# Attention's weights-times-v: the three split products over the meta keys stacked in one 80-row contraction

A Trainium2 kernel in raw Bass, reviewed for correctness before it was run.

## The reference

~~~python
import math
import jax, jax.numpy as jnp
from jax import lax
import numpy as np
D_MODEL = 1024
BATCH = 1
SEQ = 512
DEPTH = 4
CHUNK = 64
N_META = 16
N_MIXERS = 3
N_POOL_LAYERS = (DEPTH + 2) // 3
N_DIFF_LAYERS = (DEPTH + 1) // 3
N_CONV_LAYERS = DEPTH // 3
POOL_WINDOWS = (2, 4, 8, 16)
POOL_GROUP = D_MODEL // len(POOL_WINDOWS)
DA_HEADS = 8
DA_HEAD_DIM = D_MODEL // (2 * DA_HEADS)
Q_BLOCK = 128
REL_BUCKETS = 32
REL_MAX_DIST = 128
CONV_WIDTH = 31
FFN_HIDDEN = ((8 * D_MODEL + 3 * 256 - 1) // (3 * 256)) * 256
RMS_EPS = 1e-6
LN_EPS = 1e-5
SUBLN_EPS = 1e-5
kernel_name = 'hybrid_pool_diffattn_conformer_trunk'
def rmsnorm(x, g, eps=RMS_EPS):
    xf = x.astype(jnp.float32)
    y = xf * lax.rsqrt(jnp.mean(xf * xf, axis=-1, keepdims=True) + eps)
    return (y * g.astype(jnp.float32)).astype(x.dtype)
def layernorm(x, g, b, eps=LN_EPS):
    xf = x.astype(jnp.float32)
    mu = jnp.mean(xf, axis=-1, keepdims=True)
    var = jnp.mean(jnp.square(xf - mu), axis=-1, keepdims=True)
    y = (xf - mu) * lax.rsqrt(var + eps)
    return (y * g.astype(jnp.float32) + b.astype(jnp.float32)).astype(x.dtype)
def chunk_id(pos):
    return jnp.where(pos < N_META, 0, 1 + (pos - N_META) // CHUNK)
def t5_bucket(rel):
    half = REL_BUCKETS // 2
    max_exact = half // 2
    offset = jnp.where(rel > 0, half, 0)
    n = jnp.abs(rel)
    log_ratio = jnp.log(jnp.maximum(n, 1).astype(jnp.float32) / max_exact) / math.log(REL_MAX_DIST / max_exact)
    large = jnp.minimum(max_exact + (log_ratio * (half - max_exact)).astype(jnp.int32), half - 1)
    return offset + jnp.where(n < max_exact, n, large)
def trailing_mean(xg, win):
    L = xg.shape[1]
    cs0 = jnp.pad(jnp.cumsum(xg.astype(jnp.float32), axis=1), ((0, 0), (1, 0), (0, 0)))
    lagged = jnp.pad(cs0, ((0, 0), (win, 0), (0, 0)))[:, 1:L + 1]
    count = jnp.minimum(jnp.arange(1, L + 1), win).astype(jnp.float32)[None, :, None]
    return (cs0[:, 1:] - lagged) / count
def pool_mixer(h, w, b, scale):
    B_, L, _ = h.shape
    groups = []
    for g, win in enumerate(POOL_WINDOWS):
        hg = h[..., g * POOL_GROUP:(g + 1) * POOL_GROUP]
        groups.append(trailing_mean(hg, win).astype(h.dtype) - hg)
    pooled = jnp.stack(groups, axis=2)
    mixed = jnp.einsum('blgc,gcd->blgd', pooled, w).reshape(B_, L, D_MODEL)
    return (mixed + b) * scale
def diff_attention(h, w_qkv, w_o, lq1, lk1, lq2, lk2, subln_g, rel_bias_table, lam_init):
    B_, L, _ = h.shape
    q, k, v = jnp.split(h @ w_qkv, 3, axis=-1)
    Lp = -(-L // Q_BLOCK) * Q_BLOCK
    pad = ((0, 0), (0, Lp - L), (0, 0))
    q = jnp.pad(q, pad).reshape(B_, Lp, DA_HEADS, 2, DA_HEAD_DIM)
    k = jnp.pad(k, pad).reshape(B_, Lp, DA_HEADS, 2, DA_HEAD_DIM)
    v = jnp.pad(v, pad).reshape(B_, Lp, DA_HEADS, 2 * DA_HEAD_DIM)
    f32 = jnp.float32
    lam = (jnp.exp(jnp.sum(lq1.astype(f32) * lk1.astype(f32)))
           - jnp.exp(jnp.sum(lq2.astype(f32) * lk2.astype(f32))) + lam_init)
    key_pos = jnp.arange(Lp, dtype=jnp.int32)
    key_chunk = chunk_id(key_pos)
    n_blk = Lp // Q_BLOCK
    qb = q.reshape(B_, n_blk, Q_BLOCK, DA_HEADS, 2, DA_HEAD_DIM).transpose(1, 0, 2, 3, 4, 5)
    scale = DA_HEAD_DIM ** -0.5
    def one_block(args):
        qi, blk = args
        q_pos = blk * Q_BLOCK + jnp.arange(Q_BLOCK, dtype=jnp.int32)
        s = jnp.einsum('bqhcd,bkhcd->bhcqk', qi, k).astype(f32) * scale
        bias = rel_bias_table.astype(f32)[t5_bucket(key_pos[None, :] - q_pos[:, None])]
        s = s + bias.transpose(2, 0, 1)[None, :, None]
        mask = key_chunk[None, :] <= chunk_id(q_pos)[:, None]
        p = jax.nn.softmax(jnp.where(mask, s, -jnp.inf), axis=-1)
        wts = p[:, :, 0] - lam * p[:, :, 1]
        return jnp.einsum('bhqk,bkhe->bqhe', wts.astype(v.dtype), v)
    o = lax.map(one_block, (qb, jnp.arange(n_blk, dtype=jnp.int32)))
    o = o.transpose(1, 0, 2, 3, 4).reshape(B_, Lp, DA_HEADS, 2 * DA_HEAD_DIM)[:, :L]
    o = rmsnorm(o, subln_g, SUBLN_EPS) * (1.0 - lam_init)
    return o.reshape(B_, L, D_MODEL) @ w_o
def conformer_conv(h, w_in, b_in, dw_w, dw_b, ln_g, ln_b, w_out, b_out):
    a, gate = jnp.split(h @ w_in + b_in, 2, axis=-1)
    u = a * jax.nn.sigmoid(gate)
    u = jnp.pad(u, ((0, 0), (CONV_WIDTH - 1, 0), (0, 0)))
    u = lax.conv_general_dilated(u, dw_w[:, None, :], window_strides=(1,), padding='VALID',
                                 dimension_numbers=('NWC', 'WIO', 'NWC'),
                                 feature_group_count=D_MODEL) + dw_b
    u = jax.nn.silu(layernorm(u, ln_g, ln_b))
    return u @ w_out + b_out
def swiglu_ffn(h, w_gate, w_up, w_down):
    return (jax.nn.silu(h @ w_gate) * (h @ w_up)) @ w_down
def _normal(k, shape, scale):
    return jax.random.normal(k, shape, jnp.float32) * scale
def setup_inputs(seed: int = 0) -> dict:
    key = jax.random.key(seed)
    ks = jax.random.split(key, 32)
    D, F = D_MODEL, FFN_HIDDEN
    return {
        'x': _normal(ks[0], (BATCH, SEQ, D), 1.0),
        'meta_tokens': _normal(ks[1], (N_META, D), 1.0),
        'norm_mix_g': 1.0 + _normal(ks[2], (DEPTH, D), 0.05),
        'norm_ffn_g': 1.0 + _normal(ks[3], (DEPTH, D), 0.05),
        'final_norm_g': 1.0 + _normal(ks[4], (D,), 0.05),
        'rel_bias_table': _normal(ks[5], (REL_BUCKETS, DA_HEADS), 0.5),
        'pool_w': _normal(ks[6], (N_POOL_LAYERS, len(POOL_WINDOWS), POOL_GROUP, POOL_GROUP), POOL_GROUP ** -0.5),
        'pool_b': _normal(ks[7], (N_POOL_LAYERS, D), 0.02),
        'pool_scale': 0.5 + _normal(ks[8], (N_POOL_LAYERS, D), 0.05),
        'attn_w_qkv': _normal(ks[9], (N_DIFF_LAYERS, D, 3 * D), D ** -0.5),
        'attn_w_o': _normal(ks[10], (N_DIFF_LAYERS, D, D), D ** -0.5),
        'attn_lambda_q1': _normal(ks[11], (N_DIFF_LAYERS, DA_HEAD_DIM), 0.1),
        'attn_lambda_k1': _normal(ks[12], (N_DIFF_LAYERS, DA_HEAD_DIM), 0.1),
        'attn_lambda_q2': _normal(ks[13], (N_DIFF_LAYERS, DA_HEAD_DIM), 0.1),
        'attn_lambda_k2': _normal(ks[14], (N_DIFF_LAYERS, DA_HEAD_DIM), 0.1),
        'attn_subln_g': 1.0 + _normal(ks[15], (N_DIFF_LAYERS, 2 * DA_HEAD_DIM), 0.05),
        'conv_w_in': _normal(ks[16], (N_CONV_LAYERS, D, 2 * D), D ** -0.5),
        'conv_b_in': _normal(ks[17], (N_CONV_LAYERS, 2 * D), 0.02),
        'conv_dw_w': _normal(ks[18], (N_CONV_LAYERS, CONV_WIDTH, D), CONV_WIDTH ** -0.5),
        'conv_dw_b': _normal(ks[19], (N_CONV_LAYERS, D), 0.02),
        'conv_ln_g': 1.0 + _normal(ks[20], (N_CONV_LAYERS, D), 0.05),
        'conv_ln_b': _normal(ks[21], (N_CONV_LAYERS, D), 0.02),
        'conv_w_out': _normal(ks[22], (N_CONV_LAYERS, D, D), D ** -0.5),
        'conv_b_out': _normal(ks[23], (N_CONV_LAYERS, D), 0.02),
        'ffn_w_gate': _normal(ks[24], (DEPTH, D, F), D ** -0.5),
        'ffn_w_up': _normal(ks[25], (DEPTH, D, F), D ** -0.5),
        'ffn_w_down': _normal(ks[26], (DEPTH, F, D), F ** -0.5),
    }
def reference(x, meta_tokens, norm_mix_g, norm_ffn_g, final_norm_g, rel_bias_table,
              pool_w, pool_b, pool_scale,
              attn_w_qkv, attn_w_o, attn_lambda_q1, attn_lambda_k1, attn_lambda_q2, attn_lambda_k2, attn_subln_g,
              conv_w_in, conv_b_in, conv_dw_w, conv_dw_b, conv_ln_g, conv_ln_b, conv_w_out, conv_b_out,
              ffn_w_gate, ffn_w_up, ffn_w_down):
    B_ = x.shape[0]
    meta = jnp.broadcast_to(meta_tokens[None].astype(x.dtype), (B_, N_META, D_MODEL))
    h = jnp.concatenate([meta, x], axis=1)
    for i in range(DEPTH):
        mixer, j = i % N_MIXERS, i // N_MIXERS
        y = rmsnorm(h, norm_mix_g[i])
        if mixer == 0:
            y = pool_mixer(y, pool_w[j], pool_b[j], pool_scale[j])
        elif mixer == 1:
            lam_init = 0.8 - 0.6 * math.exp(-0.3 * i)
            y = diff_attention(y, attn_w_qkv[j], attn_w_o[j], attn_lambda_q1[j], attn_lambda_k1[j],
                               attn_lambda_q2[j], attn_lambda_k2[j], attn_subln_g[j], rel_bias_table, lam_init)
        else:
            y = conformer_conv(y, conv_w_in[j], conv_b_in[j], conv_dw_w[j], conv_dw_b[j],
                               conv_ln_g[j], conv_ln_b[j], conv_w_out[j], conv_b_out[j])
        h = h + y
        h = h + swiglu_ffn(rmsnorm(h, norm_ffn_g[i]), ffn_w_gate[i], ffn_w_up[i], ffn_w_down[i])
    return rmsnorm(h[:, N_META:], final_norm_g)
_drawn_inputs = setup_inputs
def setup_inputs(seed=0):
    import zlib
    import numpy as np
    out = dict(_drawn_inputs(seed))
    spreads = {}
    factors = {'conv_b_in': 6.062, 'conv_dw_b': 3.624, 'conv_ln_b': 6.416, 'conv_b_out': 4.35}
    for name, (base, spread) in spreads.items():
        noise = np.random.default_rng([zlib.crc32(name.encode()), seed]).standard_normal(out[name].shape)
        drawn = base * np.exp(spread * noise) if base else spread * noise
        out[name] = __import__('jax').numpy.asarray(drawn.astype(out[name].dtype))
    for name, factor in factors.items():
        out[name] = (out[name] * factor).astype(out[name].dtype)
    return out
~~~

## The kernel before

This version passed the check below.

Parts that the change does not touch are left out, as marked.

~~~python
import math
from contextlib import ExitStack
import numpy as np
import concourse.bass as bass
from concourse import mybir
F32 = mybir.dt.float32
F32R = mybir.dt.float32r
I32 = mybir.dt.int32
ALU = mybir.AluOpType
ACT = mybir.ActivationFunctionType
ds = bass.ds
P = 128
D = 1024
SEQ = 512
META = 16
TOK = META + SEQ
HALF = TOK // 2
NB = D // P
PAIRS = NB // 2
NF = 2816 // P
HEADS = 8
HEAD_DIM = 64
BUCKETS = 32
MAX_DIST = 128
CHUNK = 64
TAPS = 31
TENSOR_TAPS = 15
LAST_TAPS = 20
UPAD = TAPS - 1
GROUP = P // 2
PLANE = 1 + (UPAD + TOK) // 2
WINDOWS = (2, 4, 8, 16)
EDGE = max(WINDOWS)
CUT = 2 * P
OVER = CUT - EDGE + 1
TILES = 5
LAST = 32
TILE_STARTS = (0, P, OVER, OVER + P, TOK - LAST)
TILE_ROWS = (P, P, P, TOK - LAST - OVER - P, LAST)
WIDE = TOK - CUT
BAND0 = TILE_STARTS[-1] - CUT
BAND_N = P + EDGE
FIRST0 = BAND0 + CUT - OVER + WIDE
LOW0 = FIRST0 + CUT
BANDS = LOW0 + EDGE
QT = SEQ // P
RMS_EPS, LN_EPS, SUBLN_EPS = 1e-6, 1e-5, 1e-5
LAM_INIT = 0.8 - 0.6 * math.exp(-0.3 * 1)
SLOT = 1024
SLOTS = 4
HEAD_F = 4
MID_PARTS = 3
LAST_PAIRS = 3
FFN_PAIRS = 2 * MID_PARTS + LAST_PAIRS
LAST_F = 2 * LAST_PAIRS
PRODUCTS = 7
SUB = SLOT // 2
(B11, B21, B22, T3, T1, T4, T2) = range(PRODUCTS)
SPILL = 512 - HALF - META
MASKED = -1e30
LOWEST = -3e38
RSQRT_SEED = 0x5F3759DF
CUBIC = math.sqrt(0.375)
DVE_TILES = 2
LN_SINGLE = 4
LN_SUMS = tuple(range(LN_SINGLE)) + tuple(range(LN_SINGLE, NB, 2))
REL0 = -(TOK - 1)
REL_N = P - REL0
REL_PITCH = 656
BIAS0 = META + 3 * P
(ROW_MIX, ROW_FFN, ROW_POOL_B, ROW_POOL_S, ROW_CONV_IN, ROW_DW, ROW_DWB, ROW_LNG, ROW_LNB,
 ROW_CONV_OUT, ROW_SUBLN) = 0, 4, 8, 10, 12, 14, 45, 46, 47, 48, 49
ROWS = 50
(R_POOL0, R_FFN0, R_ATTN, R_FFN1, R_CONV, R_LN, R_FFN2, R_POOL3, R_FFN3) = range(9)
SUMS_OF_ROWS = (R_POOL0,)
SUMS_OF_PAIRS = (R_LN,)
SUMS_OF_SQUARES = (R_FFN0, R_FFN2, R_FFN3)
(H_IN, H_POOL0, H_FFN0, H_ATTN, H_FFN1, H_CONV, H_FFN2, H_POOL3) = range(8)
(Y_POOL0, Y_FFN0, Y_ATTN, Y_FFN1, Y_CONV, Y_FFN2, Y_POOL3, Y_FFN3) = range(8)
SPREADS = (R_FFN0, R_ATTN, R_FFN1, R_CONV, R_LN, R_FFN2, R_FFN3)
# ... lines 81 to 120 left out
class Placer:
    def __init__(self, nc, offset, end):
        self.nc, self.offset, self.end = nc, offset, end
    def __call__(self, name, shape, dt=F32):
        tensor = self.nc.alloc_sbuf_tensor_at(name, shape, dt, offset=self.offset)
        self.offset += -(-4 * int(np.prod(shape[1:])) // 32) * 32
        assert self.offset <= self.end, (name, self.offset - self.end)
        return tensor
class Memory:
    def __init__(self, nc, ctx):
# ... lines 131 to 133 left out
        ctx.enter_context(nc.sbuf_tensor("arena", [P, words], F32))
# ... lines 135 to 190 left out
        self.up4 = new("up4", [P, 4, HALF])
        new = Placer(nc, keep, end)
        self.bias = new("bias", [P, HEADS * TOK])
        self.bias_cur = new("bias_cur", [P, TOK])
        self.q = new("q", [P, TOK])
        self.k = new("k", [P, TOK])
        self.v = new("v", [P, TOK])
        self.q_hi = new("q_hi", [P, TOK], F32R)
        self.q_lo = new("q_lo", [P, TOK], F32R)
        self.k_hi = new("k_hi", [P, TOK], F32R)
        self.k_lo = new("k_lo", [P, TOK], F32R)
        self.v_hi = new("v_hi", [P, 5, P], F32R)
        self.v_lo = new("v_lo", [P, 5, P], F32R)
        self.wt_hi = new("wt_hi", [P, QT - 1, QT * P], F32R)
        self.wt_lo = new("wt_lo", [P, QT - 1, QT * P], F32R)
        self.wtm_hi = new("wtm_hi", [META, 5, P], F32R)
        self.wtm_lo = new("wtm_lo", [META, 5, P], F32R)
        self.scores = new("scores", [P, 2, TOK])
        self.weights0 = new("weights0", [P, TOK])
        self.weights1 = new("weights1", [P, TOK])
        self.weights_meta = new("weights_meta", [P, P])
        self.o_raw = new("o_raw", [P, TOK])
        self.o_sq = self.sumsq
        self.o_diag = self.square
        row_maxima = new("row_maxima", [P, 8])
        self.row_max, self.row_max1, self.neg_max = (row_maxima[:, 2 * n:2 * n + 2] for n in range(3))
        row_sums = new("row_sums", [P, 16])
        self.row_sum, self.row_eps = row_sums[:, 0:10], row_sums[:, 10:15]
        self.row_ratio = row_maxima[:, 6:7]
        self.o_x = new("o_x", [P, 5])
        self.o_r = new("o_r", [P, 5])
        self.o_t = new("o_t", [P, 5])
# ... lines 223 to 388 left out
def trunk(nc, a, out):
# ... lines 390 to 392 left out
    with ctx:
        m = Memory(nc, ctx)
        s = Semaphores(lambda name: ctx.enter_context(nc.semaphore(name)))
        x_in = [ctx.enter_context(nc.semaphore(f"x_in{i}")) for i in range(TILES)]
        raw_in = [ctx.enter_context(nc.semaphore(f"raw_in{i}")) for i in range(SLOTS)]
        ps = ctx.enter_context(nc.psum_tensor("ps", [P, 8, 512], F32))
        rel_once = nc.dram_tensor("rel_once", [HEADS, REL_PITCH], F32, kind="Internal").ap()
        bands_dram = nc.dram_tensor("bands_scratch", [P, 4, BANDS], F32, kind="Internal").ap()
        rel_dram = nc.dram_tensor("rel_scratch", [HEADS, P, REL_PITCH], F32, kind="Internal").ap()
        def vec_col(row, block):
            return m.vec[:, ds(block * ROWS + row, 1)]
        def blk(t, d, t0=0, n=TOK):
# ... lines 405 to 676 left out
        def _(pe):
# ... lines 678 to 845 left out
            def out_layer(name, hn, x_hi, x_lo, split, per_round, ready, ready0, entry, t0=0, half=HALF):
                tile0 = first[name]
                per = per_round * len(split)
                def round_of(i, head):
                    for g in range(per_round):
# ... lines 851 to 856 left out
                        for c, n in enumerate(split):
                            t = tile0 + g * len(split) + c
                            pe.wait_ge(s.lo_ready, i * per + (t + 1))
                            for kk in range(n):
# ... lines 861 to 864 left out
                                k += 1
                            mm.then_inc(s.tile_used, 1)
                round_of(0, True)
                with pe.Fori(1, NB // per_round) as i:
                    round_of(i, False)
            def conv_out():
                tile0 = first["conv_out"]
                def part(g, k):
                    mm = chunk(2 * (g % 4), HALF, (tile0 + g) % SLOTS, k * P, operand(m.cv_hi, k, 0, HALF),
                               operand(m.cv_lo, k, 0, HALF), k == 0, k == NB - 1)
                    if k == NB - 1:
                        mm.then_inc(s.tile_used, 1)
                for g in range(4):
                    pe.wait_ge(s.lo_ready, tile0 + g + 1)
# ... lines 879 to 889 left out
            def ffn(layer, r, yn, hn, t0=0, half=HALF, pooled=None):
# ... lines 891 to 930 left out
                def part(i, j):
                    t = part0 + 4 * j
                    def block_of(d, k0, k1):
# ... lines 934 to 936 left out
                        if k1 == 4 and d % 2 == 1:
                            mm.then_inc(s.tile_used, 1)
                    mats = 2 * pair_of(layer, 2 * j)
                    for d in range(4):
# ... lines 941 to 963 left out
                def down():
                    done = pair_of(layer, FFN_PAIRS)
                    def block_of(d, k0, k1):
# ... lines 967 to 969 left out
                        if k1 == LAST_F:
                            mm.then_inc(s.tile_used, 1)
                    pe.wait_ge(s.mixed, done - 1)
                    for d in range(2):
# ... lines 974 to 1034 left out
            def project(h, par, c, k0, k1):
# ... lines 1036 to 1044 left out
                for k in range(k0, k1):
# ... lines 1046 to 1053 left out
                    if kk == (7 if c < 2 else 3):
                        mm.then_inc(s.tile_used, 1)
            def score(h, par, j):
                wait(pe, s.scores_read, h * 5 + j)
# ... lines 1058 to 1061 left out
                        for c in range(2):
                            rows = slice(c * HEAD_DIM, (c + 1) * HEAD_DIM)
                            mm = pe.matmul(ps[:, (4, proj_banks(par, 1))[part] + c, col:col + k1 - k0], q[rows, q0:q0 + P],
                                           k[rows, k0:k1], start=n == 0, stop=n == 2)
                mm.then_inc(s.scores_done, 1)
            def turn_weights(h, tiles_j):
                for n, j in enumerate(tiles_j):
                    w = (m.weights0, m.weights1)[j % 2]
                    pe.wait_ge(s.weights_ready, h * 5 + (j + 1))
                    for i in range(j + 1):
                        col = (i * len(tiles_j) + n) * P
                        pe.transpose(ps[:, 7, col:col + P], w[:, META + i * P:META + (i + 1) * P], m.ident[:, :])
                    mm = pe.transpose(ps[:, 6, n * P:(n + 1) * P], w[:, 0:P], m.ident[:, :])
                return mm
            def weights_times_v(h):
                parts = [(0, META, m.wtm_hi[:, 0:QT, :].rearrange("p j e -> p (j e)"),
                          m.wtm_lo[:, 0:QT, :].rearrange("p j e -> p (j e)"), 0)]
                for i in range(QT):
                    row, cols_i = (i, slice(i * P, QT * P)) if i < QT - 1 else (1, slice(0, P))
                    parts.append((i + 1, P, m.wt_hi[:, row, cols_i], m.wt_lo[:, row, cols_i], i * P))
                for n, (vi, rows, hi, lo, q0) in enumerate(parts):
                    for x, (v, w) in enumerate(((m.v_hi, hi), (m.v_hi, lo), (m.v_lo, hi))):
                        pe.matmul(ps[:, 4, q0:QT * P], v[0:rows, vi, :], w, start=n == 0 and x == 0,
                                  stop=n == QT and x == 2)
                for x, (v, w) in enumerate(((m.v_hi, m.wtm_hi), (m.v_hi, m.wtm_lo), (m.v_lo, m.wtm_hi))):
                    mm = pe.matmul(ps[:, 5, 0:META], v[0:META, 0, :], w[:, QT, 0:META], start=x == 0, stop=x == 2)
                mm.then_inc(s.pv_done, 1)
            def o_sums(h):
                pe.wait_ge(s.o_squares, h + 1)
                for n in range(QT + 1):
                    q0 = META + n * P if n < QT else 0
                    mm = pe.matmul(ps[:, 6, n:n + 1], m.o_sq[:, q0:q0 + P], m.ones[:, 0:1], start=True, stop=True)
                mm.then_inc(s.turned, 1)
            def spread_factors(h):
                pe.wait_ge(s.o_diagonal, h + 1)
                parts = ((0, DVE_TILES), (DVE_TILES, QT)) if isinstance(h, int) and h == HEADS - 1 else ((0, QT),)
                for n, (j0, j1) in enumerate(parts):
                    if n == 1:
                        pe.wait_ge(s.o_diag_rest, 1)
                    pe.matmul(ps[:, 7, j0 * P:j1 * P], m.ones[:, :], m.o_diag[:, j0 * P:j1 * P], start=True, stop=True)
                pe.matmul(ps[:, 6, 0:META], m.ones[0:META, :], m.o_diag[0:META, QT * P:TOK], start=True, stop=True)\
                    .then_inc(s.turned, 1)
            def turn_rows(rows, meta):
                for i, tile in enumerate(rows):
                    pe.transpose(ps[:, 7, i * P:(i + 1) * P], tile, m.ident[:, :])
                pe.transpose(ps[:, 6, 0:P], meta, m.ident[:, :]).then_inc(s.turned, 1)
            def banks67_free(h, what):
                wait(pe, s.turned_lo, turn_number(h, what))
            def attn_out(g, k):
                tile = first["attn_out"] + g
# ... lines 1112 to 1126 left out
                if k == HEADS - 1:
                    mm.then_inc(s.tile_used, 1)
            def turn_last_weights(h):
                banks67_free(h + 2, "w3")
                turn_weights(h, (3,))
                pe.wait_ge(s.weights_ready, h * 5 + 5)
                pe.transpose(ps[:, 6, P:2 * P], m.weights_meta[:, :], m.ident[:, :]).then_inc(s.turned, 1)
            def attention_step(h, par, proj, mid, old):
                h1, h2 = h - 1, h - 2
# ... lines 1136 to 1152 left out
                if old:
                    if mid:
                        pe.wait_ge(s.scores_read, h1 * 5 + 1)
                    pe.wait_ge(s.turned_lo, turn_number(h, "w3") + 1)
                    weights_times_v(h2)
                if mid:
# ... lines 1159 to 1197 left out
            def attention_end():
                h2 = HEADS - 1
                turn_last_weights(h2)
                for k in range(HEADS - 4, HEADS - 2):
                    attn_out(1, k)
                pe.wait_ge(s.turned_lo, turn_number(HEADS + 1, "w3") + 1)
                weights_times_v(h2)
                for g in range(2):
# ... lines 1206 to 1268 left out
        def ahead(name, n_groups, per_group, rounds):
            t0 = first[name]
            def tiles_of(last, g):
                shift = (rounds - 1) * (n_groups // rounds) * per_group if last else 0
                base = t0 + 2 + g * per_group
# ... lines 1274 to 1277 left out
        def _(act):
            def split_hi(t, i, per, n):
# ... lines 1280 to 1283 left out
                if t >= SLOTS:
                    act.wait_ge(s.tile_used, i * per + (t - SLOTS + 1))
                act.activation(m.w_hi[:, slot, 0:n], m.w_raw[:, slot, 0:n], ACT.Copy).then_inc(s.hi_ready, 1)
            def y_hi(d, hn, yn, row, t0, n):
                act.wait_ge(s.h_ready, d + (NB * hn + 1))
                act.activation(blk(m.y_hi, d, t0, n), blk(m.h, d, t0, n), ACT.Copy, scale=vec_col(row, d))\
# ... lines 1290 to 1297 left out
            def rounds(name, groups, per_group, n_rounds, epilogue, peel=False, early=0, given=None, negate=False):
                tiles_of = ahead(name, groups, per_group, n_rounds)
                per_round = groups // n_rounds
                def one(i, last, ahead=0):
                    for g in range(per_round):
                        for t, n in given[g] if last and given and g in given else tiles_of(last, g):
# ... lines 1304 to 1313 left out
                one(n_rounds - 1, True)
            def pool_layer(name, which, r, y_in, hn, yn, row):
                tile0 = first[name]
                if name == "pool0":
# ... lines 1318 to 1335 left out
                for i in range(TILES):
                    if i < TILES - 1:
                        act.wait_ge(s.z_done, (TILES - 1) * which + i + 1)
                    else:
                        act.wait_ge(s.tile_used, tile0 + 4)
                    base, n = 2 * (i % 4), TILE_ROWS[i]
                    act.activation(m.z_hi[0:n, i, :].rearrange("p (b n) -> p b n", b=2), ps[0:n, base:base + 2, :],
                                   ACT.Copy, scale=m.tok_r[0:n, i:i + 1]).then_inc(s.z_hi_ready, 1)
                    if i in (1, 2) and name == "pool0":
                        add_bias(i - 1)
# ... lines 1346 to 1354 left out
                if name == "pool0":
                    act.wait_ge(s.rel_ready, 1)
                    act.dma_start(rel_once, m.rel[:, :]).then_inc(s.rel_once_out, 16)
            def ffn(layer, hn, yn, row, t0=0, n=TOK):
                f0, hw = HEAD_F * layer, n // 2
                part0, down0 = first[f"part{layer}"], first[f"down{layer}"]
# ... lines 1361 to 1371 left out
                def operands_hi(i, q, kind, step, j=None):
                    mat = matrix_of(layer, q, kind)
                    hi = ring[kind][0]
                    if step == 1:
                        for slot in ((0, 1) if kind == "gate" else (2, 3)):
                            act.wait_ge(raw_in[slot], i * 48 + raw_count(layer, q))
                        if j is not None:
                            act.wait_ge(s.tile_used, i * 4 + (part0 + 4 * j + 2))
                        elif kind == "gate":
                            act.wait_ge(s.products, i * 28 + (14 * pair_of(layer, q) - 7))
# ... lines 1382 to 1384 left out
                    elif step == 2:
                        if j is not None:
                            act.wait_ge(s.tile_used, i * 4 + (part0 + 4 * j + 3))
                        act.wait_ge(s.sums_ready, i * 4 + (mat + 1))
                        src, sub = raw_of(kind, 2, 4), 3
                    else:
                        if j is not None:
                            act.wait_ge(s.tile_used, i * 4 + (part0 + 4 * j + 4))
                        src, sub = raw_of(kind, 0, 2), 5
                    n_sub = 3 if step == 1 else 2
                    act.activation(hi[:, sub * SUB:(sub + n_sub) * SUB], src, ACT.Copy).then_inc(s.op_hi, 1)
                def tile_hi(i, j, c):
                    act.wait_ge(raw_in[c], i * 48 + (part0 // 4 + j + 1 + pair_of(layer, 2 * j)) * 16)
# ... lines 1398 to 1464 left out
                rows = P if j < QT else META
                keys = META + (j + 1) * P if j < QT else META
                act.wait_ge(s.scores_read, h * 5 + (j + 1))
                for c in range(2):
                    e = act.activation(m.scores[0:rows, c, 0:keys], m.scores[0:rows, c, 0:keys], ACT.Exp,
                                       bias=m.neg_max[0:rows, c:c + 1], accum_out=m.row_sum[0:rows, 5 * c + j:5 * c + j + 1])
                e.then_inc(s.exps_ready, 1)
            def weights_hi(h, what, j0, j1):
                act.wait_ge(s.turned, turn_number(h, what) + 1)
                n, last = j1 + 1 - j0, j1 + 1 + (j1 == 3)
                keys = min(j1 + 1, QT - 1)
                act.activation(m.wt_hi[:, 0:keys, j0 * P:(j1 + 1) * P],
                               ps[:, 7, 0:keys * n * P].rearrange("p (i e) -> p i e", e=n * P), ACT.Copy)
                if j1 == QT - 1:
                    act.activation(m.wt_hi[:, 1, 0:P], ps[:, 7, keys * P:QT * P], ACT.Copy)
                act.activation(m.wtm_hi[:, j0:last, :],
                               ps[0:META, 6, 0:(last - j0) * P].rearrange("p (j e) -> p j e", e=P), ACT.Copy)\
                   .then_inc(s.turned_hi, 1)
            def copy_rows(h):
                act.wait_ge(s.pv_done, h + 1)
                wait(act, s.o_lo_ready, h)
                wait(act, s.o_guessed, h)
                act.activation(m.o_raw[:, META:], ps[:, 4, 0:SEQ], ACT.Copy)
                act.activation(m.o_raw[:, 0:META], ps[:, 5, 0:META], ACT.Copy).then_inc(s.o_copied, 1)
                act.wait_ge(s.o_copied, h + 1)
                act.activation(m.o_sq[:, :], m.o_raw[:, :], ACT.Square).then_inc(s.o_squares, 1)
            def rest_of_diagonal():
                act.wait_ge(s.o_rooted, 1)
                act.activation(m.o_diag[0:META, QT * P:TOK], m.ident[0:META, 0:META], ACT.Copy,
                               scale=m.o_r[0:META, QT:QT + 1])
                for j in range(DVE_TILES, QT):
                    e = act.activation(m.o_diag[:, j * P:(j + 1) * P], m.ident[:, :], ACT.Copy, scale=m.o_r[:, j:j + 1])
                e.then_inc(s.o_diag_rest, 1)
# ... lines 1498 to 1500 left out
            def attention_step(h, proj, mid, old):
                h1, h2 = h - 1, h - 2
                t0 = first["attn"]
                if not (isinstance(h, int) and h <= 2):
                    o_hi(h - 3)
                if old:
                    weights_hi(h, "w3", 3, 3)
                if proj:
                    split_hi(t0 + 2, h, 4, 512)
                elif mid:
                    split_hi(first["attn_out"] + 2, 0, 0, SLOT)
                if mid:
                    exponentials(h1, 0)
                if old:
                    copy_rows(h2)
                if mid:
                    act.wait_ge(s.turned, turn_number(h, "v") + 1)
                    act.activation(m.v_hi[:, 1:, :], ps[:, 7, :].rearrange("p (j e) -> p j e", j=QT), ACT.Copy)
                    act.activation(m.v_hi[0:META, 0, :], ps[0:META, 6, 0:P], ACT.Copy).then_inc(s.turned_hi, 1)
                if proj:
                    split_hi(t0 + 3, h, 4, 512)
                elif mid:
                    split_hi(first["attn_out"] + 3, 0, 0, SLOT)
                if mid:
                    exponentials(h1, 1)
                if proj:
                    split_hi(t0 + 4, h, 4, SLOT)
                if mid:
                    exponentials(h1, 2)
                if mid:
                    weights_hi(h, "w01", 0, 1)
                if proj:
                    split_hi(t0 + 5, h, 4, SLOT)
                if mid:
                    exponentials(h1, 3)
                if proj:
                    wait(act, s.scores_done, h * 5)
                    for c, (hi, x) in enumerate(((m.q_hi, m.q), (m.k_hi, m.k))):
                        act.wait_ge(s.qkv_read, h * 3 + (c + 1))
                        act.activation(hi[:, :], x[:, :], ACT.Copy).then_inc(s.qk_hi_ready, 1)
                if mid:
                    weights_hi(h, "w2", 2, 2)
# ... lines 1543 to 1548 left out
                act.wait_ge(x_in[i], 32 if i == 0 else 16)
                e = act.activation(m.row_squares[0:n, i, :], m.x_rows[0:n, i, :], ACT.Square,
                                   accum_out=m.tok_x[0:n, i:i + 1])
            e.then_inc(s.token_sums, 1)
            for t in range(2):
                split_hi(t, 0, 0, cols[t])
            pool_layer("pool0", 0, R_POOL0, Y_POOL0, H_POOL0, Y_FFN0, ROW_FFN + 0)
            act.wait_ge(s.lam_sums, 1)
            act.activation(m.lam_s[:, 2:4], m.lam_s[:, 0:2], ACT.Exp).then_inc(s.lam_exps, 1)
            act.wait_ge(s.bands_out, 16)
            act.wait_ge(s.rel_once_out, 16)
            act.dma_start(rel_dram, rel_once.rearrange("h (o n) -> h o n", o=1).to_broadcast([HEADS, P, REL_PITCH]))\
                .then_inc(s.rel_out, 16)
            ffn(0, H_FFN0, Y_ATTN, ROW_MIX + 1)
            attention_step(0, True, False, False)
            attention_step(1, True, True, False)
            attention_step(2, True, True, True)
            with act.Fori(3, HEADS) as h:
                attention_step(h, True, True, True)
            attention_step(HEADS, False, True, True)
            attention_step(HEADS + 1, False, False, True)
            rounds("attn_out", NB, 1, 2, lambda d: y_hi(d, H_ATTN, Y_FFN1, ROW_FFN + 1, 0, TOK), True, 2)
            ffn(1, H_FFN1, Y_CONV, ROW_MIX + 2)
            def conv_gate(c):
                par = conv_parity[0] % 2
                conv_parity[0] += 1
                wait(act, s.conv_done, c - 1)
                if not (isinstance(c, int) and c < 2):
                    swap_odd(c - 2, par)
                for tap in range(tensor_taps(c)):
                    for dst, w in ((m.tap_hi, m.vec_hi), (m.tap_lo, m.vec_lo)):
# ... lines 1580 to 1593 left out
            conv_parity = [0]
            act.wait_ge(s.tile_used, first["conv_in"])
            act.activation(m.vec_hi[:, :], m.vec[:, :], ACT.Copy).then_inc(s.vec_hi_ready, 1)
            for t in (m.tap_hi, m.tap_lo):
# ... lines 1598 to 1633 left out
        def _(dve):
            def split_lo(t, i, per, n):
# ... lines 1636 to 1639 left out
                dve.tensor_tensor(m.w_lo[:, slot, 0:n], m.w_raw[:, slot, 0:n],
                                  m.w_hi[:, slot, 0:n].bitcast(F32), ALU.subtract).then_inc(s.lo_ready, 1)
            def y_lo(d, yn, row, t0, n):
                dve.wait_ge(s.y_hi_ready, d + (NB * yn + 1))
                dve.scalar_tensor_tensor(out=blk(m.y_lo, d, t0, n), in0=blk(m.h, d, t0, n), scalar=vec_col(row, d),
# ... lines 1645 to 1693 left out
            def rounds(name, groups, per_group, n_rounds, epilogue, before=None, early=0, first_part=None, given=None,
                       split=True):
                tiles_of = ahead(name, groups, per_group, n_rounds)
                per_round = groups // n_rounds
                def one(i, last, head=False):
                    for g in range(per_round):
                        if first_part and early:
# ... lines 1701 to 1716 left out
                one(n_rounds - 1, True)
            def pool_layer(name, which, r, yn, hn, row):
                tile0 = first[name]
                def add_windows(d):
# ... lines 1721 to 1762 left out
                y_lo(NB - 1, yn, row, 0, TOK)
            def out_rounds(name, per_group, n_rounds, half, t0, bank_bias, yn, row, sets=(0, 4), early=0, given=None,
                           before_low=None):
                def add(d):
                    t = first[name]
                    dve.wait_ge(s.tile_used, d * per_group + (t + per_group))
                    base = sets[parity[0] % len(sets)]
                    parity[0] += 1
# ... lines 1771 to 1784 left out
            def ffn(layer, r, yn, row, t0=0, half=HALF):
# ... lines 1786 to 1796 left out
                def factor_lo(nth, first_t, n_t, src):
                    dve.wait_ge(s.t_hi_ready, 4 * layer + nth)
                    at = (slice(None), slice(first_t, first_t + n_t) if n_t > 1 else first_t, slice(None), slice(0, hw))
                    dve.tensor_tensor(m.t_lo[at], src, m.t_hi[at].bitcast(F32), ALU.subtract).then_inc(s.t_ready, 1)
                def factors_first():
                    low, high = x_blocks(True, hw), x_blocks(False, hw)
# ... lines 1803 to 1806 left out
                def factors_second():
# ... lines 1808 to 1811 left out
                    dve.tensor_tensor(high[:, 0], high[:, 0], high[:, 1], ALU.subtract)
                    dve.tensor_tensor(low[:, 0], high[:, 1], low[:, 0], ALU.subtract).then_inc(s.x_made, 1)
                def pair(f):
                    base = 4 * (parity[0] % 2)
                    parity[0] += 1
                    r2 = halves(m.rstd[:, t0:t0 + n], half)
                    dve.wait_ge(s.tile_used, f * 2 + (first[f"up{layer}"] + 2))
                    dve.tensor_tensor(halves(m.gate[:, 0:n], half), banks(base, half), r2, ALU.mult)\
                       .then_inc(s.gate_ready, 1)
# ... lines 1821 to 1830 left out
                    dve.tensor_tensor(blk(m.hid_lo, f, t0, n), m.hid[:, 0:n], blk(m.hid_hi, f, t0, n).bitcast(F32),
                                      ALU.subtract).then_inc(s.hidden_ready, 1)
                def first_sum(i, q, kind):
                    for slot in ((0, 1) if kind == "gate" else (2, 3)):
# ... lines 1835 to 1844 left out
                def other_sums(i, q, kind):
# ... lines 1846 to 1849 left out
                    s2 = raw_of(kind, 2, 3).rearrange("p (o c) -> p o c", o=1).to_broadcast([P, 2, SUB])
                    dve.tensor_tensor(two, two, s2, ALU.subtract).then_inc(s.sums_ready, 1)
                def prepare(i, q, kind):
                    first_sum(i, q, kind)
# ... lines 1854 to 1882 left out
                def mixed_lo(i, q, b):
                    dve.wait_ge(s.mixed_hi, i * 2 + (pair_of(layer, q) + 1))
                    dve.tensor_tensor(hid_pair(m.hid_lo, b, t0, hw), four(m.up4, hw),
                                      hid_pair(m.hid_hi, b, t0, hw).bitcast(F32), ALU.subtract).then_inc(s.mixed, 1)
                def product_pair(i, q, b, begin, second, third):
                    if b:
# ... lines 1889 to 1909 left out
                def add_part(i, j, c):
                    dve.wait_ge(s.tile_used, i * 4 + (part0 + 4 * j + c + 1))
                    hd = m.h[:, 2 * c * TOK:(2 * c + 2) * TOK].rearrange("p (d t) -> p d t", d=2)[:, :, t0:t0 + n]
                    if half == SEQ:
# ... lines 1914 to 1952 left out
                if layer == 3:
                    for c in range(SLOTS, LAST_F):
                        at = slice((c - SLOTS) * SLOT, (c - SLOTS + 1) * SLOT)
                        dve.wait_ge(s.hi_ready, down0 + c + 1)
                        dve.tensor_tensor(m.y_lo[:, at], m.w_raw[:, (down0 + c) % SLOTS, :], m.y_hi[:, at].bitcast(F32),
                                          ALU.subtract).then_inc(s.lo_ready, 1)
                    return
                if layer != 2:
# ... lines 1961 to 1999 left out
                                         op0=ALU.mult, op1=ALU.add).then_inc(s.weights_ready, 1)
                if j == QT:
                    wait(dve, s.o_guessed, h)
                    dve.scalar_tensor_tensor(out=m.row_eps[:, :], in0=m.row_sum[:, 0:5], scalar=SUBLN_EPS,
                                             in1=m.row_sum[:, 0:5], op0=ALU.mult, op1=ALU.mult)
            def weights_lo(h, what, j0, j1):
                dve.wait_ge(s.turned_hi, split_number(h, what) + 1)
                n, last = j1 + 1 - j0, j1 + 1 + (j1 == 3)
                keys = min(j1 + 1, QT - 1)
                at = (slice(None), slice(0, keys), slice(j0 * P, (j1 + 1) * P))
                dve.tensor_tensor(m.wt_lo[at], ps[:, 7, 0:keys * n * P].rearrange("p (i e) -> p i e", e=n * P),
                                  m.wt_hi[at].bitcast(F32), ALU.subtract)
                if j1 == QT - 1:
                    dve.tensor_tensor(m.wt_lo[:, 1, 0:P], ps[:, 7, keys * P:QT * P], m.wt_hi[:, 1, 0:P].bitcast(F32),
                                      ALU.subtract)
                dve.tensor_tensor(m.wtm_lo[:, j0:last, :],
                                  ps[0:META, 6, 0:(last - j0) * P].rearrange("p (j e) -> p j e", e=P),
                                  m.wtm_hi[:, j0:last, :].bitcast(F32), ALU.subtract).then_inc(s.turned_lo, 1)
            def guess_factors(h, step):
                dve.wait_ge(s.turned, turn_number(step, "sums") + 1)
                dve.scalar_tensor_tensor(out=m.o_x[:, :], in0=ps[:, 6, 0:QT + 1], scalar=1.0 / P,
                                         in1=m.row_eps[:, :], op0=ALU.mult, op1=ALU.add).then_inc(s.turned_lo, 1)
                if isinstance(h, int) and h == HEADS - 1:
                    dve.wait_ge(s.o_diagonal, h)
                rsqrt_seed(m.o_x[:, :], m.o_r[:, :]).then_inc(s.o_guessed, 1)
                if not (isinstance(h, int) and h == HEADS - 1):
                    return
                rsqrt_steps(m.o_x[:, :], m.o_r[:, :], m.o_t[:, :])
                dve.drain().then_inc(s.o_rooted, 1)
                for j in range(DVE_TILES):
                    e = dve.tensor_scalar(m.o_diag[:, j * P:(j + 1) * P], m.ident[:, :], m.o_r[:, j:j + 1], None, ALU.mult)
                e.then_inc(s.o_diagonal, 1)
            def norm_rows(h, step):
# ... lines 2033 to 2035 left out
                dve.scalar_tensor_tensor(out=m.o_raw[:, 0:META], in0=ps[:, 6, 0:META], scalar=m.sub_gain[:, 0:1],
                                         in1=m.o_raw[:, 0:META], op0=ALU.mult, op1=ALU.mult)\
                   .then_inc(s.turned_lo, 1)
                dve.drain().then_inc(s.o_normed, 1)
            def o_lo(h):
                dve.wait_ge(s.o_hi_ready, h + 1)
                dve.tensor_tensor(blk(m.o_lo, h), m.o_raw[:, :], blk(m.o_hi, h).bitcast(F32), ALU.subtract)\
                   .then_inc(s.o_lo_ready, 1)
            def read_projection(h, par, c, x, scale):
                dve.wait_ge(s.tile_used, h * 4 + (first["attn"] + (1, 2, 4)[c]))
                dve.scalar_tensor_tensor(out=halves(x[:, :]), in0=banks(proj_banks(par, c), HALF), scalar=scale,
                                         in1=halves(m.rstd[:, :]), op0=ALU.mult, op1=ALU.mult)\
                   .then_inc(s.qkv_read, 1)
            def attention_step(h, par, proj, mid, old):
# ... lines 2050 to 2057 left out
                if proj:
                    split_lo(t0 + 2, h, 4, 512)
                elif mid:
                    split_lo(first["attn_out"] + 2, 0, 0, SLOT)
                if mid:
                    combine(h1, 0)
                if proj:
                    if isinstance(h, int) and h == 0:
                        rstd_of(R_ATTN, RMS_EPS)
                    dve.drain()
                    read_projection(h, par, 0, m.q, HEAD_DIM ** -0.5)
                if mid:
                    dve.wait_ge(s.turned_hi, split_number(h, "v") + 1)
                    dve.tensor_tensor(m.v_lo[:, 1:, :], ps[:, 7, :].rearrange("p (j e) -> p j e", j=QT),
                                      m.v_hi[:, 1:, :].bitcast(F32), ALU.subtract)
                    dve.tensor_tensor(m.v_lo[0:META, 0, :], ps[0:META, 6, 0:P], m.v_hi[0:META, 0, :].bitcast(F32),
                                      ALU.subtract).then_inc(s.turned_lo, 1)
                    row_maxima(h1, par, 1)
                if proj:
                    split_lo(t0 + 3, h, 4, 512)
                elif mid:
                    split_lo(first["attn_out"] + 3, 0, 0, SLOT)
                if old:
                    guess_factors(h2, h)
                if mid:
                    combine(h1, 1)
                    row_maxima(h1, par, 2)
                if proj:
                    split_lo(t0 + 4, h, 4, SLOT)
                    read_projection(h, par, 1, m.k, 1.0)
                if mid:
                    weights_lo(h, "w01", 0, 1)
# ... lines 2090 to 2156 left out
            def conv_block(c):
# ... lines 2158 to 2160 left out
                r2 = halves(m.rstd[:, :])
                dve.wait_ge(s.tile_used, c * 2 + (first["conv_in"] + 2))
                dve.tensor_tensor(halves(m.cv_gate[:, :]), banks(base + 2, HALF), r2, ALU.mult)\
                   .then_inc(s.pairs_read, 1)
# ... lines 2165 to 2171 left out
                for n, tap in enumerate(range(tensor_taps(c), TAPS)):
# ... lines 2173 to 2182 left out
                    if n == 3:
                        dve.wait_ge(s.u_hi_ready, c + 1)
                        dve.tensor_tensor(m.u_lo[:, par, :, 1:PLANE], m.cv_u[:, :].rearrange("p (i b) -> p b i", b=2),
                                          m.u_hi[:, par, :, 1:PLANE].bitcast(F32),
                                          ALU.subtract).then_inc(s.u_lo_ready, 1)
                    if n == 5 and not (isinstance(c, int) and c == 0):
                        add_products(c - 1, 1 - par)
# ... lines 2190 to 2238 left out
INPUTS = """x meta_tokens norm_mix_g norm_ffn_g final_norm_g rel_bias_table pool_w pool_b pool_scale
# ... lines 2240 to 2242 left out
def kernel(**inputs):
# ... lines 2244 to 2247 left out
    for name in INPUTS:
        arrays[f"in_{name}"] = np.ascontiguousarray(inputs[name])
        a[name] = nc.dram_tensor(f"in_{name}", arrays[f"in_{name}"].shape, F32, kind="ExternalInput").ap()
    out = nc.dram_tensor("out_rows_dram", (1, SEQ, D), F32, kind="ExternalOutput").ap()
# ... lines 2252 to 2255 left out
~~~

## The change

The meta tokens contribute only 16 keys, yet the hi/lo split spends three matmuls on them for the main queries and three more for the meta queries. The change stacks the three operand pairs along the contraction axis in strips that start at partitions 0, 32 and 64. `wtm` then holds hi, lo, hi against hi, hi, lo in block 0 of `v_hi`, so one matmul forms the whole sum. The unused rows between strips are zeroed once before step 1 of the head pipeline, and the separate `wtm_lo` buffer goes away.

~~~diff
--- before.py
+++ after.py
@@ -56,8 +56,10 @@
 PRODUCTS = 7
 SUB = SLOT // 2
 (B11, B21, B22, T3, T1, T4, T2) = range(PRODUCTS)
 SPILL = 512 - HALF - META
+STRIP = 32
+STACK = 2 * STRIP + META
 MASKED = -1e30
 LOWEST = -3e38
 RSQRT_SEED = 0x5F3759DF
 CUBIC = math.sqrt(0.375)
@@ -202,10 +204,9 @@
         self.v_hi = new("v_hi", [P, 5, P], F32R)
         self.v_lo = new("v_lo", [P, 5, P], F32R)
         self.wt_hi = new("wt_hi", [P, QT - 1, QT * P], F32R)
         self.wt_lo = new("wt_lo", [P, QT - 1, QT * P], F32R)
-        self.wtm_hi = new("wtm_hi", [META, 5, P], F32R)
-        self.wtm_lo = new("wtm_lo", [META, 5, P], F32R)
+        self.wtm = new("wtm", [STACK, 5, P], F32R)
         self.scores = new("scores", [P, 2, TOK])
         self.weights0 = new("weights0", [P, TOK])
         self.weights1 = new("weights1", [P, TOK])
         self.weights_meta = new("weights_meta", [P, P])
@@ -1073,20 +1074,17 @@
                         pe.transpose(ps[:, 7, col:col + P], w[:, META + i * P:META + (i + 1) * P], m.ident[:, :])
                     mm = pe.transpose(ps[:, 6, n * P:(n + 1) * P], w[:, 0:P], m.ident[:, :])
                 return mm
             def weights_times_v(h):
-                parts = [(0, META, m.wtm_hi[:, 0:QT, :].rearrange("p j e -> p (j e)"),
-                          m.wtm_lo[:, 0:QT, :].rearrange("p j e -> p (j e)"), 0)]
+                v_strips = m.v_hi[0:STACK, 0, :]
+                pe.matmul(ps[:, 4, 0:QT * P], v_strips, m.wtm[:, 0:QT, :].rearrange("p j e -> p (j e)"), start=True,
+                          stop=False)
                 for i in range(QT):
                     row, cols_i = (i, slice(i * P, QT * P)) if i < QT - 1 else (1, slice(0, P))
-                    parts.append((i + 1, P, m.wt_hi[:, row, cols_i], m.wt_lo[:, row, cols_i], i * P))
-                for n, (vi, rows, hi, lo, q0) in enumerate(parts):
+                    hi, lo = m.wt_hi[:, row, cols_i], m.wt_lo[:, row, cols_i]
                     for x, (v, w) in enumerate(((m.v_hi, hi), (m.v_hi, lo), (m.v_lo, hi))):
-                        pe.matmul(ps[:, 4, q0:QT * P], v[0:rows, vi, :], w, start=n == 0 and x == 0,
-                                  stop=n == QT and x == 2)
-                for x, (v, w) in enumerate(((m.v_hi, m.wtm_hi), (m.v_hi, m.wtm_lo), (m.v_lo, m.wtm_hi))):
-                    mm = pe.matmul(ps[:, 5, 0:META], v[0:META, 0, :], w[:, QT, 0:META], start=x == 0, stop=x == 2)
-                mm.then_inc(s.pv_done, 1)
+                        pe.matmul(ps[:, 4, i * P:QT * P], v[:, i + 1, :], w, start=False, stop=i == QT - 1 and x == 2)
+                pe.matmul(ps[:, 5, 0:META], v_strips, m.wtm[:, QT, 0:META], start=True, stop=True).then_inc(s.pv_done, 1)
             def o_sums(h):
                 pe.wait_ge(s.o_squares, h + 1)
                 for n in range(QT + 1):
                     q0 = META + n * P if n < QT else 0
@@ -1476,11 +1474,12 @@
                 act.activation(m.wt_hi[:, 0:keys, j0 * P:(j1 + 1) * P],
                                ps[:, 7, 0:keys * n * P].rearrange("p (i e) -> p i e", e=n * P), ACT.Copy)
                 if j1 == QT - 1:
                     act.activation(m.wt_hi[:, 1, 0:P], ps[:, 7, keys * P:QT * P], ACT.Copy)
-                act.activation(m.wtm_hi[:, j0:last, :],
-                               ps[0:META, 6, 0:(last - j0) * P].rearrange("p (j e) -> p j e", e=P), ACT.Copy)\
-                   .then_inc(s.turned_hi, 1)
+                for at in (2 * STRIP, 0):
+                    e = act.activation(m.wtm[at:at + META, j0:last, :],
+                                       ps[0:META, 6, 0:(last - j0) * P].rearrange("p (j e) -> p j e", e=P), ACT.Copy)
+                e.then_inc(s.turned_hi, 1)
             def copy_rows(h):
                 act.wait_ge(s.pv_done, h + 1)
                 wait(act, s.o_lo_ready, h)
                 wait(act, s.o_guessed, h)
@@ -1515,9 +1514,11 @@
                     copy_rows(h2)
                 if mid:
                     act.wait_ge(s.turned, turn_number(h, "v") + 1)
                     act.activation(m.v_hi[:, 1:, :], ps[:, 7, :].rearrange("p (j e) -> p j e", j=QT), ACT.Copy)
-                    act.activation(m.v_hi[0:META, 0, :], ps[0:META, 6, 0:P], ACT.Copy).then_inc(s.turned_hi, 1)
+                    for at in (STRIP, 0):
+                        e = act.activation(m.v_hi[at:at + META, 0, :], ps[0:META, 6, 0:P], ACT.Copy)
+                    e.then_inc(s.turned_hi, 1)
                 if proj:
                     split_hi(t0 + 3, h, 4, 512)
                 elif mid:
                     split_hi(first["attn_out"] + 3, 0, 0, SLOT)
@@ -1560,8 +1561,13 @@
             act.dma_start(rel_dram, rel_once.rearrange("h (o n) -> h o n", o=1).to_broadcast([HEADS, P, REL_PITCH]))\
                 .then_inc(s.rel_out, 16)
             ffn(0, H_FFN0, Y_ATTN, ROW_MIX + 1)
             attention_step(0, True, False, False)
+            act.wait_ge(s.tile_used, first["attn"])
+            for t in (m.wtm[:, :, :], m.v_hi[0:STACK, 0:1, :]):
+                zero = m.ident[0:STACK, :].rearrange("p (o c) -> p o c", o=1).to_broadcast(list(t.shape))
+                act.activation(t, zero, ACT.Copy, scale=0.0)
+            act.drain()
             attention_step(1, True, True, False)
             attention_step(2, True, True, True)
             with act.Fori(3, HEADS) as h:
                 attention_step(h, True, True, True)
@@ -2011,11 +2017,11 @@
                                   m.wt_hi[at].bitcast(F32), ALU.subtract)
                 if j1 == QT - 1:
                     dve.tensor_tensor(m.wt_lo[:, 1, 0:P], ps[:, 7, keys * P:QT * P], m.wt_hi[:, 1, 0:P].bitcast(F32),
                                       ALU.subtract)
-                dve.tensor_tensor(m.wtm_lo[:, j0:last, :],
+                dve.tensor_tensor(m.wtm[STRIP:STRIP + META, j0:last, :],
                                   ps[0:META, 6, 0:(last - j0) * P].rearrange("p (j e) -> p j e", e=P),
-                                  m.wtm_hi[:, j0:last, :].bitcast(F32), ALU.subtract).then_inc(s.turned_lo, 1)
+                                  m.wtm[0:META, j0:last, :].bitcast(F32), ALU.subtract).then_inc(s.turned_lo, 1)
             def guess_factors(h, step):
                 dve.wait_ge(s.turned, turn_number(step, "sums") + 1)
                 dve.scalar_tensor_tensor(out=m.o_x[:, :], in0=ps[:, 6, 0:QT + 1], scalar=1.0 / P,
                                          in1=m.row_eps[:, :], op0=ALU.mult, op1=ALU.add).then_inc(s.turned_lo, 1)
@@ -2069,10 +2075,10 @@
                 if mid:
                     dve.wait_ge(s.turned_hi, split_number(h, "v") + 1)
                     dve.tensor_tensor(m.v_lo[:, 1:, :], ps[:, 7, :].rearrange("p (j e) -> p j e", j=QT),
                                       m.v_hi[:, 1:, :].bitcast(F32), ALU.subtract)
-                    dve.tensor_tensor(m.v_lo[0:META, 0, :], ps[0:META, 6, 0:P], m.v_hi[0:META, 0, :].bitcast(F32),
-                                      ALU.subtract).then_inc(s.turned_lo, 1)
+                    dve.tensor_tensor(m.v_hi[2 * STRIP:STACK, 0, :], ps[0:META, 6, 0:P],
+                                      m.v_hi[0:META, 0, :].bitcast(F32), ALU.subtract).then_inc(s.turned_lo, 1)
                     row_maxima(h1, par, 1)
                 if proj:
                     split_lo(t0 + 3, h, 4, 512)
                 elif mid:
~~~

## The check

The check is the build for the chip, then a run in the instruction-level simulator with its race detector on. The run must end, and the outputs must be finite and agree with the reference within bounds. The ways it can end:

A. it passes
B. a data race: two accesses to the same memory (SBUF, PSUM or DRAM) that nothing orders, a PSUM bank conflict among them
C. a semaphore race: a wait that different increments can meet, or an increment or clear that is not ordered with a wait and can change what the wait sees
D. deadlock or hang: instructions wait on each other for ever, whether the build finds the cycle, the simulator stops, or the run times out
E. NaN or inf turns up in an output or on the way
F. wrong values: finite, but they differ from the reference by more than the check allows
G. a read of memory that was never written or still holds another tile's data, or an access out of bounds
H. the build refuses the kernel: no space, an operand or instruction that the hardware rules do not allow, or a check of the builder such as low-precision accumulation
I. the chip stops the program with an error

## The review, before the run

**Algebra.** Weights strips: `wtm[0:16]` hi, `wtm[32:48]` lo, `wtm[64:80]` hi. V strips: `v_hi[0:16]` hi, `v_hi[32:48]` hi, `v_hi[64:80]` lo. The row sums give hi·hi + hi·lo + lo·hi, the same three terms as before. Both hi strips are the same ACT Copy of the same PSUM, so the lo subtraction from strip 0 matches both.

**Gap rows.** The 80-row matmuls read rows 16–31 and 48–63, which no per-head write fills. The one-time fill covers `m.wtm[:, :, :]` and `m.v_hi[0:STACK, 0:1, :]` whole. It computes 0 × `ident`, which is finite, so stale FFN data cannot leak through. Later writes stay inside the strips, so the zeros last for all eight heads.

**Fill against arena reuse.** These addresses belonged to the FFN. `act.wait_ge(s.tile_used, first["attn"])` puts the fill after every FFN-0 matmul. ACT has also passed `qkv_read` 1 and 2 in step 0, and DVE drained before the first of those, so DVE's FFN accesses are finished. DVE's reads already needed `first["attn"] + 2`, so the wait cannot deadlock. `act.drain()` separates the fill from ACT's later strip writes.

**v_hi.** In steps with `old`, ACT runs `copy_rows(h2)`, which waits `pv_done`, before it writes v for h1. PE's read of the previous head is therefore complete. Step 1 has no previous reader. The `turned_hi` increment sits on the last of the two meta copies, and ACT completes in order. DVE waits for it before reading `v_hi[0:META]` and writing `v_hi[64:80]`.

**wtm.** The "w01" and "w2" writes of step h follow `copy_rows(h2)`. The "w3" writes follow the previous step's `copy_rows`. DVE's strip at 32 waits on `turned_hi`. PE waits `turned_lo` for "w3" before `weights_times_v`, and DVE's own wait orders ACT's strips behind that.

**Semaphore counts.** Each two-copy loop still issues one `turned_hi` increment through `e`. `turned_lo` and `pv_done` also keep one increment per event, so `turn_number` and `split_number` stay valid in the `Fori`.

**PSUM.** ACT reads bank 6 twice, both before `turned_hi`; DVE reads it afterwards, and PE reuses it only after `turned_lo`. Bank 4 opens with one `start=True` matmul over all 512 columns. The 12 that follow accumulate, and the last one stops. Bank 5 is one start/stop matmul of 16 columns.

**Operand rules.** Strips start on quadrant boundaries and hold 16 rows. DVE's two inputs both start at partition 0, one in PSUM and one in SBUF; only the output is in another quadrant. The Trainium skill's VectorE page restricts differing quadrants for two SBUF inputs, which is not this case. The moving operand is [80, 512] and the stationary [80, 128], both F32R. The broadcast uses the same rearrange/`to_broadcast` idiom as existing code.

**Uninitialised reads.** `v_lo[:, 0, :]` is no longer written and no longer read; the loop uses blocks 1–4. `wtm[:, QT, :]` is zeroed and then filled by "w3".

**Least trusted place.** Dropping one [.., 5, 128] buffer moves `scores`, `weights0`, `weights_meta`, `o_raw` and the row statistics down by 2,560 bytes. They now alias different FFN bytes. Their visible first writes come after FFN 0, and `attn_out` separates their last reads from FFN 1. `weights_meta` and `row_sum` column 4 appear to be filled for only 16 rows but are read over 128. If they rely on an earlier write at that address rather than a memset in the omitted lines, the move could matter. The cross-partition outputs on ACT and DVE are the second doubt, should the builder object.

Numerics: only the summation order changes.

Chances: A 87%, B 4%, C 1%, D 1%, E 1%, F 2%, G 2%, H 2%, I 0%.

Forecast: A

## The result

The version passed the check. It also gave the right result on a Trainium2 chip.

## An earlier try

An earlier version of this change failed with a data race:

~~~text
RaceCondition: Single-core race (core 0)
WRITE(v_hi_100) without proper synchronization with prior op WRITE(v_hi_100) which is Activation instruction #203, but this WRITE is only synchronized with Activation instructions through #201.
Prior Instruction I-13312 : ACT Activation out=[dt.float32r@v_hi_100_set:[[640, 80], [1, 128]]] in=[dt.float32@ident_55_set:[[128, 80], [1, 128]], 0, 0, 0] func=ActivationFunctionType.Copy 
Current Instruction I-13321 : ACT Activation out=[dt.float32r@v_hi_100_set+20480:[[640, 16], [1, 128]]] in=[dt.float32@ps_set+3072:[[4096, 16], [1, 128]], 0, 1, 0] func=ActivationFunctionType.Copy 
~~~

From that version to this one:

~~~diff
--- before.py
+++ after.py
@@ -1560,18 +1560,19 @@
             act.wait_ge(s.rel_once_out, 16)
             act.dma_start(rel_dram, rel_once.rearrange("h (o n) -> h o n", o=1).to_broadcast([HEADS, P, REL_PITCH]))\
                 .then_inc(s.rel_out, 16)
             ffn(0, H_FFN0, Y_ATTN, ROW_MIX + 1)
             attention_step(0, True, False, False)
             act.wait_ge(s.tile_used, first["attn"])
             for t in (m.wtm[:, :, :], m.v_hi[0:STACK, 0:1, :]):
                 zero = m.ident[0:STACK, :].rearrange("p (o c) -> p o c", o=1).to_broadcast(list(t.shape))
                 act.activation(t, zero, ACT.Copy, scale=0.0)
+            act.drain()
             attention_step(1, True, True, False)
             attention_step(2, True, True, True)
             with act.Fori(3, HEADS) as h:
                 attention_step(h, True, True, True)
             attention_step(HEADS, False, True, True)
             attention_step(HEADS + 1, False, False, True)
             rounds("attn_out", NB, 1, 2, lambda d: y_hi(d, H_ATTN, Y_FFN1, ROW_FFN + 1, 0, TOK), True, 2)
             ffn(1, H_FFN1, Y_CONV, ROW_MIX + 2)
             def conv_gate(c):
~~~

## Which parts matter

Each of these was run through the same check:

- the change without its part at lines 1519 to 1519 (from `act.activation(m.v_hi[0:META, 0, :], ps[0:META, 6, 0:P], ACT.Copy).the`) of the kernel before: passed the check

## Why

**The fill against the strip writes.** Before step 1, ACT zeroes all of `wtm` and `m.v_hi[0:STACK, 0:1, :]`. In step 1 it then writes strips into the same `v_hi` rows. Both writes come from ACT, and program order alone was not accepted.

The earlier try shows this. The flagged write is at `v_hi_100_set+20480` with a partition pitch of 640, and 20480 / 640 = 32, which is `STRIP`. Its source, `ps_set+3072`, is 6 × 512, which is bank 6. So it is the first copy of `for at in (STRIP, 0):`. The prior write is the fill, `[[640, 80], [1, 128]]` read from `ident`. The tool found the current write synchronised only "through #201", while the fill was #203. The only difference from that version to this one is `act.drain()`, and this version passed. The one line decides between B and A, and it also stands between the `wtm` fill and the later `wtm` strips.

**The fill against FFN 0.** `act.wait_ge(s.tile_used, first["attn"])` orders the fill after PE's earlier tiles. In step 0, ACT also waits `qkv_read` 1 and 2, which DVE raises after `dve.drain()`. Whether the explicit wait is needed on top of that was not run.

**Gap rows.** The 80-row matmuls read rows 16–31 and 48–63, which no per-head write touches. The fill makes them zero in both operands. Without it they would hold stale or unwritten data, a read that ending G names (not run).

**Reuse from head to head.** `copy_rows(h2)` waits `pv_done` at `h + 1` before ACT overwrites `v_hi`, or `wtm` in "w01" and "w2". The "w3" columns are overwritten after the previous step's `copy_rows`. DVE's strips follow `turned_hi`, so they inherit that order. Had the new copies been placed before `copy_rows(h2)`, that wait would not have covered them; whether their waits on `turned` would have depends on PE lines that are left out (not run).

**Hi before lo.** In both loops, strip 0 is written last, and `e.then_inc(s.turned_hi, 1)` hangs on that last copy. DVE subtracts strip 0, so its input is ready. There is still one increment per event; an increment in each pass of the loop would have shifted every later count (not run). PE reads all strips after `pe.wait_ge(s.turned_lo, turn_number(h, "w3") + 1)`.

**PSUM.** One `start=True` matmul opens all 512 columns of bank 4. The other 12 use `start=False` and stop at the last. Bank 5 needs one matmul with `start=True, stop=True`.

**Numerics.** The strips pair hi·hi, hi·lo and lo·hi, as before.

**What the evidence does not settle.** With the part at line 1519 left out, only strip 0 of `v_hi` is written by ACT. Rows 32–47 then keep the fill's zeros, so v_hi × w_lo for the meta keys vanishes. That run still passed. The check's bounds therefore do not see this term, and the pass does not prove that strip right; the pairing above does, by reading.

The run also shows no fault in the shifted addresses of `scores` and the buffers behind it. The lines that order them are partly left out, so what protects each one is not shown.

## On a chip

The version also gave the right result on a Trainium2 chip, so the stacked matmuls and cross-quadrant writes ran there without visible harm. Every strip written across quadrants feeds a low-order term, so the result alone does not show that those writes landed right. The Trainium skill's page "VectorE: DVE Perf Modes" ties its hang to an instruction with two SBUF tensor inputs in different quadrants; the changed subtractions have one SBUF and one PSUM input. Nothing shown says how tight the chip's comparison was, or whether it would notice a lost low-order term.

## The review in hindsight

The forecast was right. The step that decided it is short: "`act.drain()` separates the fill from ACT's later strip writes." The earlier try bears it out exactly, since without that line the fill of `v_hi` and the copy into rows 32–47 are reported as a race. The head-to-head orders, through `pv_done`, `turned_hi` and `turned_lo`, were traced line by line and agree with the pass.

Two weaknesses are real but small. The drain got one sentence, while "Least trusted place" went to the buffers moved by the freed `wtm_lo`. The code shows two ACT writes to the same rows, ordered by the drain, and that pair turned out to be the fragile spot.

The review also closed numerics with "only the summation order changes". That is correct, but it did not ask whether the check could tell if a strip were missing. The run with line 1519 left as it was shows that for one strip it cannot.

## What to carry to other kernels

When a change adds a one-time fill of a buffer that the same engine later overwrites in part, look for an explicit drain or semaphore between the two writes; here the race detector rejected program order on one engine. When operands are stacked along the contraction axis, check that every unused row adds nothing (here it is zero in both operands; finite stale data would add wrong terms) and that the strips pair term by term. A pass does not prove a small correction term: a run with one strip left at zero stayed within the bounds, so low-order parts must be checked by reading.
